# A change to a kernel

A Trainium2 kernel in raw Bass. Each change is traced through the code before it is run; then its result is given, and at the end why.

## The inputs

From the reference program:

~~~python
D_MODEL = 1024
BATCH = 1
SEQ = 2048
DEPTH = 1
CHUNK = 64
Q_BLOCK = 128
MIX_WIDTH = D_MODEL
DIFF_WIDTH = MIX_WIDTH // 2
HGRN_WIDTH = MIX_WIDTH - DIFF_WIDTH
DIFF_HEAD_DIM = 64
DIFF_HEADS = DIFF_WIDTH // (2 * DIFF_HEAD_DIM)
HGRN_EXPAND = 128
HGRN_HEADS = HGRN_WIDTH // HGRN_EXPAND
HGRN_DK = HGRN_EXPAND
HGRN_DV = HGRN_WIDTH // HGRN_HEADS
D_FF = ((8 * D_MODEL + 3 * 256 - 1) // (3 * 256)) * 256
NORM_EPS = 1e-6
IN_WIDTHS = (
    2 * DIFF_HEADS * DIFF_HEAD_DIM,
    2 * DIFF_HEADS * DIFF_HEAD_DIM,
    DIFF_HEADS * 2 * DIFF_HEAD_DIM,
    HGRN_HEADS * HGRN_DK,
    HGRN_HEADS * HGRN_DK,
    HGRN_HEADS * HGRN_DV,
    HGRN_HEADS * HGRN_DV,
)
D_IN = sum(IN_WIDTHS)
SPLIT_POINTS = tuple(int(v) for v in np.cumsum(IN_WIDTHS)[:-1])
kernel_name = "hymba_diffattn_hgrn2_trunk"
_drawn_inputs = setup_inputs
def setup_inputs(seed: int = 0) -> dict:
    key = jax.random.key(seed)
    ks = jax.random.split(key, 17)
    def normal(k, shape, scale):
        return jax.random.normal(k, shape, jnp.float32) * scale
    return {
        "x": normal(ks[0], (BATCH, SEQ, D_MODEL), 1.0),
        "attn_norm_g": 1.0 + normal(ks[1], (DEPTH, D_MODEL), 0.02),
        "w_in": normal(ks[2], (DEPTH, D_MODEL, D_IN), D_MODEL ** -0.5),
        "q_norm_g": 1.0 + normal(ks[3], (DEPTH, DIFF_HEAD_DIM), 0.02),
        "k_norm_g": 1.0 + normal(ks[4], (DEPTH, DIFF_HEAD_DIM), 0.02),
        "lambda_q1": normal(ks[5], (DEPTH, DIFF_HEAD_DIM), 0.1),
        "lambda_k1": normal(ks[6], (DEPTH, DIFF_HEAD_DIM), 0.1),
        "lambda_q2": normal(ks[7], (DEPTH, DIFF_HEAD_DIM), 0.1),
        "lambda_k2": normal(ks[8], (DEPTH, DIFF_HEAD_DIM), 0.1),
        "subln_g": 1.0 + normal(ks[9], (DEPTH, 2 * DIFF_HEAD_DIM), 0.02),
        "lower_bounds": normal(ks[10], (DEPTH, HGRN_HEADS * HGRN_DK), 0.1),
        "hgrn_norm_g": 1.0 + normal(ks[11], (DEPTH, HGRN_DV), 0.02),
        "w_out": normal(ks[12], (DEPTH, MIX_WIDTH, D_MODEL), MIX_WIDTH ** -0.5),
        "ffn_norm_g": 1.0 + normal(ks[13], (DEPTH, D_MODEL), 0.02),
        "w_gate": normal(ks[14], (DEPTH, D_MODEL, D_FF), D_MODEL ** -0.5),
        "w_up": normal(ks[15], (DEPTH, D_MODEL, D_FF), D_MODEL ** -0.5),
        "w_down": normal(ks[16], (DEPTH, D_FF, D_MODEL), D_FF ** -0.5),
    }
def setup_inputs(seed=0):
    import zlib
    import numpy as np
    out = dict(_drawn_inputs(seed))
    spreads = {}
    factors = {'q_norm_g': 4.432,
     'k_norm_g': 5.52,
     'lambda_q1': 8.0,
     'lambda_k2': 2.952,
     'subln_g': 4.934,
     'hgrn_norm_g': 6.869,
     'ffn_norm_g': 4.325}
    for name, (base, spread) in spreads.items():
        noise = np.random.default_rng([zlib.crc32(name.encode()), seed]).standard_normal(out[name].shape)
        drawn = base * np.exp(spread * noise) if base else spread * noise
        out[name] = __import__('jax').numpy.asarray(drawn.astype(out[name].dtype))
    for name, factor in factors.items():
        out[name] = (out[name] * factor).astype(out[name].dtype)
    return out
~~~

## The kernel

This version passes the check below. Parts that the changes do not touch are left out, as marked.

~~~python
# ... lines 1 to 3 stand in the diff
P = 128
D = 1024
SEQ = 2048
DH = 64
HEADS = 4
W = 512
D_FF = 2816
EPS = 1e-6
LAM_INIT = 0.8 - 0.6
TB = 512
BLOCKS = SEQ // TB
SUB = TB // P
# ... lines 16 to 19 left out
HALF_SLABS = KS // 2
FS = D_FF // P
OPERANDS = 7
AT_B11, AT_T2, AT_T4, AT_T3, AT_T1, AT_B21, AT_B22 = range(OPERANDS)
AT_A11, AT_S2, AT_A22, AT_S3, AT_S1, AT_A12, AT_S4, AT_A21 = range(OPERANDS + 1)
# ... lines 25 to 31 left out
    def __init__(self, sem, credit=0):
        self.sem, self.credit = sem, credit
    def wait(self, eng, value):
        eng.wait_ge(self.sem, value + self.credit)
class Alloc:
# ... lines 37 to 43 stand in the diff
        return self.ctx.enter_context(self.nc.semaphore(f"{self.prefix}_{name}"))
def make_constants(nc, ident, pair_sel, ones, eps):
# ... lines 46 to 65 left out
def make_level_masks(nc, pool, masks, work, made):
    width = masks.shape[2]
    chunks = width // (P // 2)
    steps = 0
    for m in range(masks.shape[1]):
# ... lines 71 to 75 left out
        for base, sign, end in ((0, 1, 0), (j - 1, -1, 1)):
# ... lines 77 to 81 left out
        nc.gpsimd.tensor_copy(masks[:, m, :], work[:]).then_inc(made, 1)
        steps += 4
def load_quadrants(sp, source, pair, dst, sem):
    view = source.rearrange("(s p) n -> p s n", p=P)
# ... lines 86 to 91 stand in the diff
    def __init__(self, a, landed, shared, lent):
# ... lines 93 to 107 left out
        for part, name in zip((slice(0, DH), slice(DH, P)), names):
            sp.dma_start(tile[part].bitcast(F32), head_rows(mid[name], h, 0, tokens)).then_inc(sem, 16)
def load_keys(sp, mid, h, tokens, dst, sem):
    for part, name in ((slice(0, DH), "qk_hi"), (slice(DH, P), "qk_lo")):
# ... lines 112 to 114 left out
def project(nc, x, attn_g, w_in, q_g, k_g, ident, pair_sel, eps, out, masks, early, lambdas, subln_g, hgrn_g, w_out,
            out_operands):
    KH = KS // 2
    Q, K, V, HQ, HF, HI, HG = range(7)
    ORDER = (Q, K, HF, HQ, HG, HI, V)
    UNITS = 2 * len(ORDER)
    TOTAL = BLOCKS * UNITS
    GROUPS = BLOCKS * len(ORDER)
# ... lines 123 to 153 left out
        prod = [a.bank(f"prod{t}") for t in range(SUB)]
# ... lines 155 to 183 left out
        sums_made = a.sem("sums_made")
# ... lines 185 to 192 left out
        stored = [a.sem(f"stored{b}") for b in range(2)]
# ... lines 194 to 500 left out
            def turn_slab(nb, s):
                if s == 0:
                    pe.wait_ge(x_scaled, (nb + 1) * SUB)
                if (nb - 1) * KS + s >= 2:
                    pe.wait_ge(h_lo_made, (nb - 1) * KS + s - 1)
                for t in range(SUB):
                    last = pe.transpose(turned[s % 2][:, t * P:(t + 1) * P], x_tok[:, t, s * P:(s + 1) * P], ident[:])
                last.then_inc(slab_turned, 1)
# ... lines 509 to 556 left out
def mix_tokens(nc, mid, ident, eps, mask, mix, early, out_operands, first_full, first_full_in, first_b, first_b_in):
    C = P
    LEVELS = HGRN_LEVELS
    CH = TB // C
    HALF = HEADS // 2
    HC = HALF * CH
    RUN = C // 2
    UPDATES = LEVELS + 1
    FILLS = ([("diagonal", h, n) for h in range(2) for n in range(HALF)]
# ... lines 566 to 569 left out
    STEPS = SEQ // P
    TOTAL = HEADS * STEPS
    assert HEADS == BLOCKS and FILL_STEPS < STEPS
# ... lines 573 to 578 stand in the diff
    TURNS = SEQ // 512
    FIRST_CHUNK_STEP = 3
# ... lines 581 to 585 left out
    def tiles_in(s, g):
# ... lines 587 to 599 stand in the diff
            for r in range(len(runs[s, m])):
                RUN_AT[s, m, r] = len(RUN_AT)
    freed, last_in = {}, {}
    for (s, m, r), n in RUN_AT.items():
        bank, _, width = runs[s, m][r]
# ... lines 605 to 622 stand in the diff
    for s in range(TOTAL + 2):
        if 1 <= s <= TOTAL:
# ... lines 625 to 629 left out
    with ExitStack() as ctx:
# ... lines 631 to 651 left out
        o_all = [a.sb(f"o_all{b}", [P, STEPS, P]) for b in range(2)]
        o_sq = a.sb("o_sq", [P, P])
        o_sumsq = a.sb("o_sumsq", [P, STEPS])
        o_rms = a.sb("o_rms", [P, STEPS])
        o_rrms = a.sb("o_rrms", [P, STEPS])
        stage = [a.sb(f"stage{b}", [P, 512]) for b in range(STAGES)]
        ring = ctx.enter_context(nc.psum_tensor("att_ring", [P, RING * 512], F32))
# ... lines 659 to 661 left out
        rq, rk, rf = early.rows(0), early.rows(1), early.rf
        rv, rgate = (r.sb(n, [P, CH, W]) for n in ("v", "gate"))
        whole = [None] + [r.sb(f"whole{m}", [P, HEADS * TB >> m]) for m in range(1, LEVELS + 1)]
        rscore = r.sb("score", [P, HEADS, CH, C])
        k_tok = r.sb("k_tok", [P, CH, HEADS, C])
        state = r.sb("state", [P, HEADS, C])
        ro = r.sb("o", [P, CH, W])
        ro_sq = r.sb("o_sq", [P, W])
        ro_sumsq = r.sb("o_sumsq", [P, CH, HEADS])
        ro_rms = r.sb("o_rms", [P, CH * HEADS])
# ... lines 672 to 677 stand in the diff
        q_in = [early.q_in, a.sem("q_in1")]
# ... lines 679 to 685 left out
        exp_made = a.sem("exp_made")
# ... lines 687 to 694 left out
        o_squared = a.sem("o_squared")
        o_rms_made = a.sem("o_rms_made")
        o_rrms_made = a.sem("o_rrms_made")
        o_normed = a.sem("o_normed")
        staged = a.sem("staged")
        stored = [a.sem(f"stored{b}") for b in range(STAGES)]
# ... lines 701 to 704 left out
        fill_read = r.sem("fill_read")
# ... lines 706 to 710 left out
        r_gated = r.sem("gated")
# ... lines 712 to 720 stand in the diff
            return t[:, side * HALF:(side + 1) * HALF, :].rearrange("p h n -> p (h n)")
        def runs_of(t, side, m, right):
# ... lines 723 to 728 left out
        def _(sp):
# ... lines 730 to 736 left out
            def load_v(h):
                src = mid["v"][:, h * P:(h + 1) * P].rearrange("(t p) n -> p t n", p=P)
                sp.dma_start(v[h % 2], src).then_inc(v_in[h % 2], 16)
# ... lines 740 to 746 stand in the diff
                else:
                    dst = mix[W + (c - TURNS) * P:W + (c - TURNS + 1) * P, h * TB:(h + 1) * TB]
                sp.dma_start(dst, stage[n % STAGES][:]).then_inc(stored[n % STAGES], 16)
# ... lines 750 to 756 left out
            for h in range(HEADS):
# ... lines 758 to 781 left out
                if not last:
# ... lines 783 to 786 left out
                    sp.wait_ge(fill_done, filled(h, len(FILLS) - 1))
                    load_features(sp, mid["hq"], h + 1, rq[:], rqk_in)
                    load_tokens(rv, "hv", h + 1, rv_in)
# ... lines 790 to 801 stand in the diff
        @block.gpsimd
        def _(pool):
            def product(h, m):
                src = whole[m][:] if m else rf[:].rearrange("p h n -> p (h n)")
                src = src.rearrange("p (n s) -> p n s", s=2)
# ... lines 807 to 819 left out
            for h in range(HEADS):
# ... lines 821 to 837 left out
                if h + 1 < HEADS:
# ... lines 839 to 842 left out
                        product(h + 1, m)
# ... lines 844 to 849 stand in the diff
                b = s % 2
                for n, (bank, key, width) in enumerate(runs[s, m]):
                    act.wait_ge(max_made, 2 * s + m + 1)
                    nc.scalar.activation(expo[b][:, m, key:key + width], ring[:, bank * 512:bank * 512 + width], ACT.Exp,
                                         bias=neg_max[:, b, m:m + 1], accum_out=row_sum[:, b, m, n:n + 1]).then_inc(exp_made, 1)
            def take_group(s, g):
                k, n = WEIGH[s, g], tiles_in(s, g) * P
                slot = SLOT["w", s, g]
                act.wait_ge(slot_turned, slot + 1)
                if k >= WT:
# ... lines 860 to 866 stand in the diff
                col = g_col if c < TURNS else rg_col
                nc.scalar.activation(stage[n % STAGES][:], turned[slot % 2][:], ACT.Copy, scale=col[:]).then_inc(slot_taken, 1)
                act.wait_ge(slot_taken, slot + 1)
# ... lines 870 to 878 left out
            def read_fill(h, n):
# ... lines 880 to 883 left out
                if kind == "k":
                    nc.scalar.activation(k_tok[:, c].rearrange("p h n -> p (h n)"), fill_bank[:], ACT.Copy).then_inc(fill_read, 1)
                    return
                if h * CH + c:
                    act.wait_ge(r_summed, h * CH + c)
# ... lines 889 to 902 stand in the diff
                    act.wait_ge(r_rrms_made, h + 1)
                    act.wait_ge(r_gated, h + 1)
                    head = c - TURNS
                    for t in range(CH):
                        part = ro[:, t, head * C:(head + 1) * C]
                        at = t * HEADS + head
                        nc.scalar.activation(part, part, ACT.Copy, scale=ro_rrms[:, at:at + 1]).then_inc(r_scaled, 1)
            act.wait_ge(chain, 2)
            nc.scalar.activation(lam_exps[:], lam_dots[:], ACT.Exp).then_inc(lam_exp_made, 1)
            for s in range(TOTAL + 2):
                h, j = divmod(s, STEPS)
                live = s < TOTAL
                groups = range(groups_of(s - 1)) if 1 <= s <= TOTAL else ()
                if live:
# ... lines 917 to 924 stand in the diff
                    take_group(s - 1, g)
# ... lines 926 to 930 left out
                    take_group(s - 1, g)
# ... lines 932 to 941 stand in the diff
        @block.vector
        def _(dve):
# ... lines 944 to 956 left out
            def combine(s):
# ... lines 958 to 967 left out
                nc.vector.scalar_tensor_tensor(out=expo[b][:, 0, 0:n], in0=expo[b][:, 1, 0:n], scalar=ratio[:, b:b + 1],
                                               in1=expo[b][:, 0, 0:n], op0=ALU.mult, op1=ALU.add).then_inc(combined, 1)
            def read_fill(h, n):
# ... lines 971 to 985 stand in the diff
                    dve.wait_ge(whole_made, (h + 1) * LEVELS)
                    for hh in range(HEADS):
                        last = nc.vector.scalar_tensor_tensor(out=state[:, hh, :], in0=state[:, hh, :],
                                                              scalar=whole[LEVELS][:, hh * CH + at:hh * CH + at + 1],
                                                              in1=fill_bank[:, hh * C:(hh + 1) * C], op0=ALU.mult, op1=ALU.add)
# ... lines 991 to 1001 stand in the diff
# ... lines 1002 to 1014 left out
            for s in range(TOTAL + 2):
# ... lines 1016 to 1024 left out
                if live:
# ... lines 1026 to 1033 stand in the diff
                j = s % STEPS
                q, b = slice(j % GROUP * P, (j % GROUP + 1) * P), s // GROUP % 2
# ... lines 1036 to 1041 stand in the diff
                        dst = ring[:, at:at + wide]
# ... lines 1043 to 1060 left out
            def weigh(s, g):
# ... lines 1062 to 1068 left out
                    last = pe.matmul(out_bank[:, 0:P], wt[WEIGH[s, g] % WT][:, t * P:(t + 1) * P], v[h % 2][:, kt, :], start=kt == 0, stop=kt == j)
                last.then_inc(group_used, 1)
            def turn_chunk(h, c):
                slot = SLOT["f", h, c]
                if c < TURNS:
                    pe.wait_ge(o_normed, h * STEPS + (c + 1) * GROUP)
                else:
                    pe.wait_ge(r_scaled, (h * HEADS + c - TURNS + 1) * CH)
                open_slot(slot)
                for t in range(GROUP):
                    src = o_all[h % 2][:, c * GROUP + t, :] if c < TURNS else ro[:, t, (c - TURNS) * C:(c - TURNS + 1) * C]
                    last = pe.transpose(turned[slot % 2][:, t * P:(t + 1) * P], src, ident[:])
# ... lines 1081 to 1093 stand in the diff
                        pe.wait_ge(k_ready[side], h * LEVELS + at)
                    for hc in range(HC):
# ... lines 1096 to 1102 stand in the diff
                        for s in range(2):
# ... lines 1104 to 1156 left out
def feed(nc, x, mix, ffn_g, w_gate, w_up, ident, eps, x_mid, out_operands, operands, ff, first_full, first_full_in,
         first_b, first_b_in):
    PAIRS = FS // 2
    OUT_GROUPS = SEQ // P // 2
    PER_HALF = 2 * PAIRS
    GROUPS = OUT_GROUPS + 2 * PER_HALF
# ... lines 1163 to 1167 left out
    TILE21, TILE11, TILE22, TILE12 = range(4)
    PLACE = {TILE21: (1, 0), TILE11: (0, 0), TILE22: (1, 1), TILE12: (0, 1)}
    with ExitStack() as ctx:
        a = Alloc(nc, ctx, "feed")
        g_col = a.sb("g_col", [P, KS])
        full = [first_full, a.sb("full", [P, OPERANDS + 1, HALF_SLABS, P])[:]]
# ... lines 1174 to 1194 left out
        sums_made = a.sem("sums_made")
# ... lines 1196 to 1198 left out
        b_lo_made = a.sem("b_lo_made")
# ... lines 1200 to 1219 left out
        stored = [a.sem(f"stored{i}") for i in range(3)]
        ff_sums_stored = a.sem("ff_sums_stored")
        block = ctx.enter_context(nc.Block())
        def set_of(g):
            return sum(1 for s in STARTS[1:] if g >= s)
        def opens_set(g):
            return g in STARTS
        def closes_set(g):
            return g + 1 in ENDS[:-1]
        def is_up(g):
            return g >= OUT_GROUPS and g % 2 == 1
# ... lines 1231 to 1244 left out
        def result(g, tile):
# ... lines 1246 to 1252 stand in the diff
                if g >= 2:
# ... lines 1254 to 1284 left out
            def store_t(p, first, end):
                for n in range(first, end):
                    at, src = ((AT_T3, t3[:]), (AT_T1, results[1][:, 1, :]), (AT_T2, results[1][:, 3, :]), (AT_T4, results[1][:, 2, :]))[n]
                    sp.wait_ge(t_made, 4 * p + n + 1)
                    sp.dma_start(operand_of(p, at), src).then_inc(t_stored, 16)
# ... lines 1290 to 1307 left out
            for g in range(GROUPS):
                p = turns(g)
                for pos in range(OPERANDS):
                    if closes_set(g):
                        load_b(set_of(g) + 1, pos)
                    if pos == 0:
# ... lines 1314 to 1317 left out
                        if g > OUT_GROUPS and is_up(g - 1):
# ... lines 1319 to 1330 stand in the diff
                    store(g, TILE11)
                    store(g, TILE22)
            store_sums(GROUPS - 1)
            for tile in (TILE11, TILE21, TILE22):
                sp.wait_ge(stored[tile], 16 * ups_before(GROUPS))
            sp.wait_ge(ff_sums_stored, 4 * 16 * ups_before(GROUPS))
# ... lines 1337 to 1351 stand in the diff
                if p:
                    pool.wait_ge(t_stored, 16 * 4 * p)
                nc.gpsimd.tensor_tensor(t3[:], b22, b12, ALU.subtract).then_inc(t_made, 1)
# ... lines 1355 to 1361 left out
            def ff_sums(g):
# ... lines 1363 to 1368 left out
                nc.gpsimd.tensor_tensor(s1, a21, a22, ALU.add).then_inc(ff_summed, 1)
                pool.wait_ge(ff_summed, done + 1)
                nc.gpsimd.tensor_tensor(a21, a11, a21, ALU.subtract).then_inc(ff_summed, 1)
# ... lines 1372 to 1379 stand in the diff
                    differences(turns(g))
# ... lines 1381 to 1383 left out
        @block.scalar
# ... lines 1385 to 1392 stand in the diff
                act.wait_ge(b_in[i], 16 * (n + 1))
                nc.scalar.activation(b_hi[i][:], b_lo[i].bitcast(F32), ACT.Copy).then_inc(b_hi_made, 1)
            def sigmoid(g, tile):
                if tile == TILE11:
                    act.wait_ge(prod_done, OPERANDS * g + 6)
                else:
                    act.wait_ge({TILE12: c12_made, TILE21: c21_made, TILE22: c22_made}[tile], g + 1)
                if g > OUT_GROUPS:
                    act.wait_ge(used, 4 * (g - 1) + tile + 1)
                else:
                    act.wait_ge(x_stored, 16 * 2 * OUT_GROUPS)
                    act.wait_ge(h_scaled, 2 * OUT_GROUPS)
                nc.scalar.activation(silu[:, tile, :], result(g, tile), ACT.Sigmoid).then_inc(sigmoid_made, 1)
# ... lines 1406 to 1424 left out
            def read_slab(p, s):
                act.wait_ge(slab_turned, HALF_SLABS * p + s + 1)
                if p and s == 0:
                    act.wait_ge(quads_stored, 16 * 3 * p)
                    act.wait_ge(t_stored, 16 * 4 * p)
                src = turned[s % 2][:].rearrange("p (k f n) -> p k f n", k=2, n=P)
                for k in range(2):
                    slab = k * HALF_SLABS + s
# ... lines 1433 to 1464 stand in the diff
                            sigmoid(g, TILE11)
# ... lines 1466 to 1470 left out
        def _(dve):
            def low(g, batch):
                first, end = ((0, 2), (2, 4), (4, 7))[batch]
                dve.wait_ge(a_hi_made, 3 * g + batch + 1)
                nc.vector.tensor_tensor(a_lo[:, first:end], full[g % 2][:, first:end], a_hi[:, first:end].bitcast(F32),
                                        ALU.subtract).then_inc(a_lo_made, 1)
            def low_b(n, i):
                dve.wait_ge(b_hi_made, OPERANDS * n + i + 1)
                nc.vector.tensor_tensor(b_lo[i], b_lo[i].bitcast(F32), b_hi[i][:].bitcast(F32), ALU.subtract).then_inc(b_lo_made, 1)
            def use(g, tile):
                if tile == TILE11:
                    dve.wait_ge(prod_done, OPERANDS * g + 6)
                else:
                    dve.wait_ge({TILE12: c12_made, TILE21: c21_made, TILE22: c22_made}[tile], g + 1)
                if g < OUT_GROUPS:
                    f, t = PLACE[tile]
                    dst = x_tok[:, f, t * TB:(t + 1) * TB]
                    dve.wait_ge(x_in[f], 16 * (g + 1))
                    nc.vector.tensor_tensor(dst, result(g, tile), dst, ALU.add).then_inc(used, 1)
                elif not is_up(g):
                    dve.wait_ge(sigmoid_made, 4 * ups_before(g) + tile + 1)
                    nc.vector.tensor_tensor(silu[:, tile, :], result(g, tile), silu[:, tile, :], ALU.mult).then_inc(used, 1)
                else:
                    dve.wait_ge(used, 4 * (g - 1) + tile + 1)
                    if tile == TILE11 and ups_before(g):
                        dve.wait_ge(stored[TILE11], 16 * ups_before(g))
                        dve.wait_ge(ff_summed, 4 * ups_before(g))
                    dst = ff11() if tile == TILE11 else result(g, tile)
                    nc.vector.tensor_tensor(dst, result(g, tile), silu[:, tile, :], ALU.mult).then_inc(used, 1)
# ... lines 1500 to 1526 left out
            def scale(p, f):
                n, done = 2 * p + f, 2 * p + 2 - f
                dve.wait_ge(rms_made, done)
                nc.vector.reciprocal(rrms[:, n:n + 1], rms[:, n:n + 1]).then_inc(rrms_made, 1)
                dve.wait_ge(rrms_made, done)
# ... lines 1532 to 1565 stand in the diff
                    if pos == 6:
# ... lines 1567 to 1573 left out
        def _(pe):
# ... lines 1575 to 1578 left out
            def turn_slab(p, s):
                if s == 0:
                    pe.wait_ge(h_scaled, 2 * (p + 1))
                if HALF_SLABS * p + s >= 2:
                    pe.wait_ge(slab_read, 2 * (HALF_SLABS * p + s - 1))
                for k in range(2):
                    slab = k * HALF_SLABS + s
                    for f in range(2):
                        at = (2 * k + f) * P
                        last = pe.transpose(turned[s % 2][:, at:at + P], h_tok[:, f, slab * P:(slab + 1) * P], ident[:])
                last.then_inc(slab_turned, 1)
            for g in range(GROUPS):
                n, p = set_of(g), turns(g)
                banks = (x_bank[g % 2], y_bank, z_bank, v_bank)
                for pos in range(OPERANDS):
# ... lines 1594 to 1613 left out
                    for s in range(HALF_SLABS):
                        hi, lo = right(b_hi[pos][:], n, s), right(b_lo[pos], n, s)
                        pe.matmul(dst, a_hi[:, pos, s, :], hi, start=opens and s == 0, stop=False, skip_group_check=True)
# ... lines 1617 to 1625 stand in the diff
    COLS = 512
    B11, B21, T2, T3, T4, T1, B22 = range(OPERANDS)
    STEPS = OPERANDS * PAIRS
    PIECES = OPERANDS * SLABS
    RAWS = 5
    OUTS = len(stored)
# ... lines 1632 to 1636 left out
    with ExitStack() as ctx:
# ... lines 1638 to 1647 left out
        prod = [a.bank(f"prod{q}") for q in range(PAIRS)]
# ... lines 1649 to 1662 left out
        left, right = slice(0, COLS), slice(COLS, D)
        LIES = {B11: (0, left), B21: (1, left), T2: (1, right), T3: (1, right), T4: (1, right), T1: (0, right), B22: (1, right)}
        SUMS = {B11: 0, B21: 0, T2: 2, T3: 1, T4: 3, T1: 1, B22: 0}
# ... lines 1666 to 1732 left out
            def sums(i):
                o = i // SLABS
                r = w_raw[i % RAWS]
                b11, b12, b21, b22 = r[:, 0, left], r[:, 0, right], r[:, 1, left], r[:, 1, right]
                done = sums_through(i) - SUMS[o]
                if SUMS[o]:
                    pool.wait_ge(w_in[i % RAWS], 16 * (i // RAWS + 1))
                if o == T3:
                    nc.gpsimd.tensor_tensor(b22, b22, b12, ALU.subtract).then_inc(w_summed, 1)
                if o in (T1, T2, T4):
                    nc.gpsimd.tensor_tensor(b12, b12, b11, ALU.subtract).then_inc(w_summed, 1)
                if o == T4:
                    nc.gpsimd.tensor_tensor(b22, b22, b21, ALU.subtract).then_inc(w_summed, 1)
                if o in (T2, T4):
                    pool.wait_ge(w_summed, done + SUMS[o] - 1)
                    nc.gpsimd.tensor_tensor(b22, b22, b12, ALU.subtract).then_inc(w_summed, 1)
# ... lines 1749 to 1875 left out
        eps = a.sb("eps", [P, 1])
        y_stored = [a.sem(f"y_stored{b}") for b in range(4)]
        early_in = [a.sem(f"early_{n}_in") for n in ("k", "q", "rf", "rqk", "small")]
        first_full_in, *first_b_in = (a.sem(f"first_{n}_in") for n in ("full", "b0", "b1"))
# ... lines 1880 to 1911 left out
    for i, (shape, dtype) in enumerate(_OUTS):
# ... lines 1913 to 1918 left out
~~~

## The check

Each version is built for the chip and then run in the instruction-level simulator with its race detector on. The run must end, and the outputs must be finite and agree with the reference within bounds. A version can fail by a data race, a semaphore race, a deadlock, NaN or inf, wrong values, a read of memory that it has not written, or a refusal by the build. The simulator fills memory that was never written with NaN and refuses most reads of bytes that still belong to an earlier tile.

## Change 1, to the kernel above

~~~diff
--- before.py
+++ after.py
@@ -1,3 +1,4 @@
+import math
 from contextlib import ExitStack
 import concourse.bass as bass
 from concourse import mybir
@@ -37,7 +38,11 @@
     def __init__(self, nc, ctx, prefix):
         self.nc, self.ctx, self.prefix = nc, ctx, prefix
     def sb(self, name, shape, dt=F32):
-        return self.ctx.enter_context(self.nc.sbuf_tensor(f"{self.prefix}_{name}", shape, dt))
+        tensor = self.ctx.enter_context(self.nc.sbuf_tensor(f"{self.prefix}_{name}", shape, dt))
+        size = math.prod(shape[1:]) * (1 if dt == mybir.dt.uint8 else 4)
+        if -(-size // 32) % 2:
+            self.ctx.enter_context(self.nc.sbuf_tensor(f"{self.prefix}_{name}_fill", [P, 8], F32))
+        return tensor
     def bank(self, name):
         return self.ctx.enter_context(self.nc.psum_tensor(f"{self.prefix}_{name}", [P, 512], F32))
     def sem(self, name):
@@ -86,6 +91,13 @@
     for at, k, f in ((AT_A21, 0, 1), (AT_A22, 1, 1), (AT_A11, 0, 0), (AT_A12, 1, 0)):
         col = (2 * pair + f) * P
         sp.dma_start(dst[:, at], view[:, k * HALF_SLABS:(k + 1) * HALF_SLABS, col:col + P]).then_inc(sem, 16)
+def sum_quadrants(nc, pool, f, made, done):
+    nc.gpsimd.tensor_tensor(f[:, AT_S1], f[:, AT_A21], f[:, AT_A22], ALU.add).then_inc(made, 1)
+    nc.gpsimd.tensor_tensor(f[:, AT_S3], f[:, AT_A11], f[:, AT_A21], ALU.subtract).then_inc(made, 1)
+    pool.wait_ge(made, done + 1)
+    nc.gpsimd.tensor_tensor(f[:, AT_S2], f[:, AT_S1], f[:, AT_A11], ALU.subtract).then_inc(made, 1)
+    pool.wait_ge(made, done + 3)
+    nc.gpsimd.tensor_tensor(f[:, AT_S4], f[:, AT_A12], f[:, AT_S2], ALU.subtract).then_inc(made, 1)
 def load_operand(sp, source, dst, sem):
     sp.dma_start(dst[:].bitcast(F32), source).then_inc(sem, 16)
 class First:
@@ -573,6 +585,8 @@
     RING = 4
     RUN_BANKS = 2
     GROUP = 512 // P
+    SPARE = RING - 1
+    SPARE_FILLS = 2 * GROUP
     WT = 4
     STAGES = 3
     CHUNKS = SEQ // 512 + HEADS
@@ -587,13 +601,17 @@
         return min(GROUP, s % STEPS + 1 - g * GROUP)
     runs, at = {}, 0
     for s in range(TOTAL):
+        banks = SPARE if s % STEPS < GROUP else RING
+        if s % STEPS == GROUP:
+            at = SPARE - 1
         for m in range(2):
             runs[s, m], key, left = [], 0, (s % STEPS + 1) * P
             while left:
-                n = min(RING - at, RUN_BANKS, -(-left // 512))
+                at %= banks
+                n = min(banks - at, RUN_BANKS, -(-left // 512))
                 width = min(left, n * 512)
                 runs[s, m].append((at, key, width))
-                at, key, left = (at + n) % RING, key + width, left - width
+                at, key, left = at + n, key + width, left - width
     RUN_AT = {}
     for s in range(TOTAL):
         for m in range(2):
@@ -605,18 +623,32 @@
         mine = range(bank, bank + -(-width // 512))
         freed[s, m, r] = max([last_in.get(x, -1) for x in mine]) + 1
         last_in.update({x: n for x in mine})
+    spare_free = [max([0] + [RUN_AT[s, m, r] + 1 for (s, m, r) in RUN_AT if s < h * STEPS
+                             and runs[s, m][r][0] <= SPARE < runs[s, m][r][0] + -(-runs[s, m][r][2] // 512)])
+                  for h in range(HEADS)]
+    first_spare = {h: min((s, m, r) for (s, m, r) in RUN_AT if s >= h * STEPS
+                          and runs[s, m][r][0] + -(-runs[s, m][r][2] // 512) > SPARE) for h in range(HEADS)}
     MAX_RUNS = max(len(rs) for rs in runs.values())
     assert all(len(runs[s, 0]) == len(runs[s, 1]) for s in range(TOTAL))
     def runs_through(s, m):
         return RUN_AT[s, m, len(runs[s, m]) - 1] + 1
     def partial_runs(s, m):
         return sum(len(runs[key]) for key in runs if key <= (s, m) and len(runs[key]) > 1)
+    LAST_CHUNKS = (*range(TURNS, CHUNKS), *range(TURNS))
+    LAST_TAKEN = {TOTAL - 1: LAST_CHUNKS[:2], TOTAL: LAST_CHUNKS[2:5], TOTAL + 1: LAST_CHUNKS[5:]}
+    LAST_ROOTS = TOTAL - 2
+    EARLY_ROWS = STEPS - GROUP
+    def order_of(h):
+        return LAST_CHUNKS if h == HEADS - 1 else range(CHUNKS)
+    def chunk_number(h, c):
+        return h * CHUNKS + order_of(h).index(c)
     def chunks_at(s):
         h, j = divmod(s, STEPS)
-        if s == TOTAL + 1:
-            return [(HEADS - 1, c) for c in range(CHUNKS)]
+        if s in LAST_TAKEN:
+            return [(HEADS - 1, c) for c in LAST_TAKEN[s]]
         first = 2 * (j - FIRST_CHUNK_STEP)
         if 0 < h < HEADS and 0 <= first < CHUNKS:
+            assert s not in LAST_TAKEN
             return [(h - 1, first), (h - 1, first + 1)]
         return []
     SLOT, WEIGH = {}, {}
@@ -672,6 +704,7 @@
         ro_rrms = r.sb("o_rrms", [P, CH * HEADS])
         rg_col = early.rg_col
         fill_bank = r.bank("fill")
+        fill_banks = [fill_bank[:], ring[:, SPARE * 512:(SPARE + 1) * 512]]
         small_in = early.small_in
         chain = a.sem("chain")
         lam_exp_made = a.sem("lam_exp_made")
@@ -712,9 +745,12 @@
         r_rms_made = r.sem("rms_made")
         r_rrms_made = r.sem("rrms_made")
         r_scaled = r.sem("scaled")
+        first_summed = a.sem("first_summed")
         block = ctx.enter_context(nc.Block())
         def filled(h, n):
             return h * len(FILLS) + n + 1
+        def bank_of(n):
+            return fill_banks[n % 2 if n < SPARE_FILLS else 0]
         def fill_at(*key):
             return FILLS.index(key)
         def half(t, side):
@@ -740,7 +776,7 @@
             def load_tokens(tile, name, b, sem):
                 sp.dma_start(tile[:], mid[name][b * TB:(b + 1) * TB, :].rearrange("(c p) n -> p c n", p=P)).then_inc(sem, 16)
             def store(h, c):
-                n = h * CHUNKS + c
+                n = chunk_number(h, c)
                 sp.wait_ge(staged, n + 1)
                 if c < TURNS:
                     dst = mix[h * P:(h + 1) * P, c * 512:(c + 1) * 512]
@@ -790,12 +826,12 @@
                     step_scored(h, STEPS - 1)
                     load_rest_k(h + 1)
                     load_q(h + 1, 1)
-            for c in range(CHUNKS):
+            for c in LAST_CHUNKS:
                 store(HEADS - 1, c)
-                if c == 1:
+                if c == 0:
                     sp.wait_ge(fill_done, filled(HEADS - 1, len(FILLS) - 1))
                     for b in range(STAGES):
-                        sp.wait_ge(stored[b], 16 * len(range(b, (HEADS - 1) * CHUNKS + 1, STAGES)))
+                        sp.wait_ge(stored[b], 16 * len(range(b, chunk_number(HEADS - 1, 0) + 1, STAGES)))
                     load_quadrants(sp, mix, 0, first_full, first_full_in)
             for b in range(STAGES):
                 sp.wait_ge(stored[b], 16 * len(range(b, HEADS * CHUNKS, STAGES)))
@@ -844,6 +880,8 @@
                     pool.wait_ge(fill_read, filled(h, len(FILLS) - 1))
                     product(h + 1, LEVELS - 1)
                 gate(h)
+            pool.wait_ge(first_full_in, 64)
+            sum_quadrants(nc, pool, first_full, first_summed, 0)
         @block.scalar
         def _(act):
             def exponentiate(s, m):
@@ -860,7 +898,7 @@
                     act.wait_ge(group_used, k - WT + 1)
                 nc.scalar.activation(wt[k % WT][:, 0:n], turned[slot % 2][:, 0:n], ACT.Copy).then_inc(slot_taken, 1)
             def take_chunk(h, c):
-                slot, n = SLOT["f", h, c], h * CHUNKS + c
+                slot, n = SLOT["f", h, c], chunk_number(h, c)
                 act.wait_ge(slot_turned, slot + 1)
                 if n >= STAGES:
                     act.wait_ge(stored[n % STAGES], 16 * (n // STAGES))
@@ -889,14 +927,16 @@
                 nc.scalar.activation(ro_sq[:], fill_bank[:], ACT.Square).then_inc(r_squared, 1)
                 act.wait_ge(r_squared, h * CH + c + 1)
                 nc.scalar.activation(ro[:, c], fill_bank[:], ACT.Copy).then_inc(fill_read, 1)
-            def take_roots(h):
+            def take_row_roots(h, first, end):
+                act.wait_ge(o_squared, h * STEPS + end)
+                nc.scalar.activation(o_rms[:, first:end], o_sumsq[:, first:end], ACT.Sqrt, bias=eps[:], scale=1.0 / P).then_inc(o_rms_made, 1)
+            def take_roots(h, rows):
                 act.wait_ge(r_summed, (h + 1) * CH)
                 nc.scalar.activation(ro_rms[:], ro_sumsq[:].rearrange("p c h -> p (c h)"), ACT.Sqrt, bias=eps[:], scale=1.0 / C).then_inc(r_rms_made, 1)
-                act.wait_ge(o_squared, (h + 1) * STEPS)
-                nc.scalar.activation(o_rms[:], o_sumsq[:], ACT.Sqrt, bias=eps[:], scale=1.0 / P).then_inc(o_rms_made, 1)
+                take_row_roots(h, 0, rows)
             def normalise(h, c):
                 if c < TURNS:
-                    act.wait_ge(o_rrms_made, h + 1)
+                    act.wait_ge(o_rrms_made, HEADS + 1 if (h, c) == (HEADS - 1, TURNS - 1) else h + 1)
                     for t in range(c * GROUP, (c + 1) * GROUP):
                         nc.scalar.activation(o_all[h % 2][:, t, :], o_all[h % 2][:, t, :], ACT.Copy, scale=o_rrms[:, t:t + 1]).then_inc(o_normed, 1)
                 else:
@@ -917,8 +957,10 @@
                     exponentiate(s, 0)
                 if s >= 2 and groups_of(s - 2) > 2:
                     read_output(s - 2)
-                if j == 1 and h:
-                    take_roots(h - 1)
+                if j == 1 and 0 < h < HEADS:
+                    take_roots(h - 1, STEPS)
+                if s == LAST_ROOTS:
+                    take_roots(HEADS - 1, EARLY_ROWS)
                 if live and j < FILL_STEPS:
                     read_fill(h, 2 * j)
                 for g in groups[:2]:
@@ -932,10 +974,10 @@
                 if 0 < len(groups) <= 2:
                     read_output(s - 1)
                 if s == TOTAL + 1:
-                    normalise(HEADS - 1, 0)
+                    take_row_roots(HEADS - 1, EARLY_ROWS, STEPS)
                 for head, c in chunks_at(s):
-                    if s == TOTAL + 1 and c + 1 < CHUNKS:
-                        normalise(head, c + 1)
+                    if s == TOTAL + 1:
+                        normalise(head, c)
                     take_chunk(head, c)
                 for head, c in chunks_at(s + 1) if s < TOTAL else ():
                     normalise(head, c)
@@ -971,15 +1013,16 @@
                 kind, side, at = FILLS[n]
                 if kind in ("k", "output"):
                     return
+                src = bank_of(n)
                 dve.wait_ge(fill_done, filled(h, n))
                 if kind == "diagonal":
-                    nc.vector.tensor_tensor(rscore[:, side * HALF + at], fill_bank[:].rearrange("p (c t) -> p c t", t=C),
+                    nc.vector.tensor_tensor(rscore[:, side * HALF + at], src.rearrange("p (c t) -> p c t", t=C),
                                             ident[:].unsqueeze(1).to_broadcast([P, CH, C]), ALU.mult).then_inc(fill_read, 1)
                 elif kind == "level":
                     dve.wait_ge(fill_read, filled(h, n) - 1)
                     dst = rscore[:, side * HALF:(side + 1) * HALF].rearrange("p h c (n s j) -> p (h c n) s j", s=2, j=1 << at)[:, :, 1, :]
                     nc.vector.copy_predicated(dst, mask[:, at].rearrange("p (n j) -> p n j", j=1 << at),
-                                              fill_bank[:].rearrange("p (n j) -> p n j", j=1 << at)).then_inc(fill_read, 1)
+                                              src.rearrange("p (n j) -> p n j", j=1 << at)).then_inc(fill_read, 1)
                 else:
                     if h * CH + at:
                         dve.wait_ge(state_made, (h * CH + at) * (HEADS - 1))
@@ -991,11 +1034,14 @@
                         last.then_inc(state_made if hh < HEADS - 1 else fill_read, 1)
                     dve.wait_ge(r_squared, h * CH + at + 1)
                     nc.vector.tensor_reduce(ro_sumsq[:, at], ro_sq[:].rearrange("p (h n) -> p h n", n=C), AX.X, ALU.add).then_inc(r_summed, 1)
-            def invert_roots(h):
+            def invert_roots(h, rows):
                 dve.wait_ge(r_rms_made, h + 1)
                 nc.vector.reciprocal(ro_rrms[:], ro_rms[:]).then_inc(r_rrms_made, 1)
                 dve.wait_ge(o_rms_made, h + 1)
-                nc.vector.reciprocal(o_rrms[:], o_rms[:]).then_inc(o_rrms_made, 1)
+                nc.vector.reciprocal(o_rrms[:, 0:rows], o_rms[:, 0:rows]).then_inc(o_rrms_made, 1)
+            def invert_last_roots():
+                dve.wait_ge(o_rms_made, HEADS + 1)
+                nc.vector.reciprocal(o_rrms[:, EARLY_ROWS:], o_rms[:, EARLY_ROWS:]).then_inc(o_rrms_made, 1)
             nc.vector.memset(state[:], 0.0)
             nc.vector.memset(early_rows[:].bitcast(F32), 0.0).then_inc(masks_made, 1)
             nc.vector.memset(late_keys[:].bitcast(F32), 0.0).then_inc(masks_made, 1)
@@ -1026,8 +1072,12 @@
                     maximum(s, 1)
                 if fills:
                     read_fill(h, 2 * j + 1)
-                if live and h and j == FIRST_CHUNK_STEP - 2 or s == TOTAL + 1:
-                    invert_roots(h - 1)
+                if live and h and j == FIRST_CHUNK_STEP - 2:
+                    invert_roots(h - 1, STEPS)
+                if s == LAST_ROOTS:
+                    invert_roots(HEADS - 1, EARLY_ROWS)
+                if s == TOTAL + 1:
+                    invert_last_roots()
         @block.tensor
         def _(pe):
             def score(s, m):
@@ -1036,6 +1086,8 @@
                 for n, (bank, key, width) in enumerate(runs[s, m]):
                     if freed[s, m, n]:
                         pe.wait_ge(exp_made, freed[s, m, n])
+                    if (s, m, n) == first_spare[s // STEPS]:
+                        pe.wait_ge(fill_read, filled(s // STEPS, SPARE_FILLS - 1))
                     for k in range(key, key + width, 512):
                         wide = min(512, key + width - k)
                         at = bank * 512 + k - key
@@ -1081,13 +1133,17 @@
                 last.then_inc(slot_turned, 1)
             def fill(h, n):
                 kind, side, at = FILLS[n]
-                if filled(h, n) > 1:
-                    pe.wait_ge(fill_read, filled(h, n) - 1)
+                out = bank_of(n)
+                if n == 1:
+                    if h:
+                        pe.wait_ge(exp_made, spare_free[h])
+                elif filled(h, n) > 2:
+                    pe.wait_ge(fill_read, filled(h, n) - (2 if 0 < n < SPARE_FILLS else 1))
                 if kind == "diagonal":
                     head = side * HALF + at
                     for c in range(CH):
                         tok = slice(c * C, (c + 1) * C)
-                        last = pe.matmul(fill_bank[:, tok], rk[:, head, tok], rq[:, head, tok], start=True, stop=True)
+                        last = pe.matmul(out[:, tok], rk[:, head, tok], rq[:, head, tok], start=True, stop=True)
                 elif kind == "level":
                     pe.wait_ge(q_ready[side], h * UPDATES + at + 1)
                     if at:
@@ -1096,7 +1152,7 @@
                         head, c = side * HALF + hc // CH, hc % CH
                         tok = slice(c * C, (c + 1) * C)
                         queries = rq[:, head, tok].rearrange("p (n s j) -> p n s j", s=2, j=1 << at)[:, :, 1, :]
-                        dst = fill_bank[:, hc * RUN:(hc + 1) * RUN].rearrange("p (n j) -> p n j", j=1 << at)
+                        dst = out[:, hc * RUN:(hc + 1) * RUN].rearrange("p (n j) -> p n j", j=1 << at)
                         last = pe.matmul(dst, rk[:, head, tok], queries, start=True, stop=True)
                 elif kind == "k":
                     if at == 0:
@@ -1246,7 +1302,10 @@
             return {TILE11: x_bank[g % 2][:], TILE12: c12(g), TILE21: c21(g), TILE22: c22(g)}[tile]
         def turns(g):
             return g - 1 if 0 < g <= OUT_GROUPS else None
-        EARLY = 3
+        def turned_after(g):
+            return (3, 4) if g < OUT_GROUPS else (4, 5)
+        EARLY = 2
+        LATE = {0: (2, 3), 1: (4,), 2: (5,), 3: (6,)}
         @block.sync
         def _(sp):
             def load_a(g):
@@ -1319,12 +1378,10 @@
                             store_sums(g - 1)
                     if pos == 1 and 0 < g < OUT_GROUPS:
                         load_x(g)
-                    if pos == 3 and p is not None:
+                    if pos == 5 and p is not None:
                         store_quads(p)
-                    if pos == 4 and p is not None:
-                        store_t(p, 0, 2)
-                    if pos == 5 and p is not None:
-                        store_t(p, 2, 4)
+                    if pos == 6 and p is not None:
+                        store_t(p, 0, 4)
                     if pos == 5 and is_up(g):
                         store(g, TILE21)
                 if is_up(g):
@@ -1337,15 +1394,8 @@
         @block.gpsimd
         def _(pool):
             def sums(g):
-                f = full[g % 2]
-                done = 4 * g
                 pool.wait_ge(full_in[g % 2], 64 * (g // 2 + 1))
-                nc.gpsimd.tensor_tensor(f[:, AT_S1], f[:, AT_A21], f[:, AT_A22], ALU.add).then_inc(sums_made, 1)
-                nc.gpsimd.tensor_tensor(f[:, AT_S3], f[:, AT_A11], f[:, AT_A21], ALU.subtract).then_inc(sums_made, 1)
-                pool.wait_ge(sums_made, done + 1)
-                nc.gpsimd.tensor_tensor(f[:, AT_S2], f[:, AT_S1], f[:, AT_A11], ALU.subtract).then_inc(sums_made, 1)
-                pool.wait_ge(sums_made, done + 3)
-                nc.gpsimd.tensor_tensor(f[:, AT_S4], f[:, AT_A12], f[:, AT_S2], ALU.subtract).then_inc(sums_made, 1)
+                sum_quadrants(nc, pool, full[g % 2], sums_made, 4 * (g - 1))
             def differences(p):
                 b11, b12, b21, b22 = (results[1][:, n, :] for n in range(4))
                 pool.wait_ge(slab_read, 2 * HALF_SLABS * (p + 1))
@@ -1372,8 +1422,9 @@
                 nc.gpsimd.tensor_tensor(s2, s1, a11, ALU.subtract).then_inc(ff_summed, 1)
                 pool.wait_ge(ff_summed, done + 3)
                 nc.gpsimd.tensor_tensor(s4, a12, s2, ALU.subtract).then_inc(ff_summed, 1)
-            sums(0)
             for g in range(GROUPS):
+                if opens_set(g):
+                    pool.wait_ge(b_lo_made, OPERANDS * (set_of(g) + 1))
                 if g + 1 < GROUPS:
                     sums(g + 1)
                 if turns(g) is not None:
@@ -1385,8 +1436,8 @@
         def _(act):
             def high(g, batch):
                 first, end, sums, after = ((0, 2, 3, 2), (2, 4, 3, 4), (4, 7, 4, 7))[batch]
-                act.wait_ge(sums_made, 4 * g + sums)
                 if g:
+                    act.wait_ge(sums_made, 4 * (g - 1) + sums)
                     act.wait_ge(prod_done, OPERANDS * (g - 1) + after)
                 nc.scalar.activation(a_hi[:, first:end], full[g % 2][:, first:end], ACT.Copy).then_inc(a_hi_made, 1)
             def high_b(n, i):
@@ -1433,32 +1484,36 @@
                     nc.scalar.activation(quads[:, k, :, s, :], src[:, k], ACT.Copy, scale=g_col[:, slab:slab + 1]).then_inc(slab_read, 1)
             high(0, 0)
             high_b(0, 0)
+            high_b(0, 1)
             high(0, 1)
-            for i in range(1, EARLY):
-                high_b(0, i)
             for g in range(GROUPS):
                 p = turns(g)
                 for pos in range(OPERANDS):
                     if pos == 0:
-                        high(g, 2)
-                        if is_up(g):
-                            sigmoid(g - 1, TILE12)
                         if p is not None:
                             root(p, 1, TILE22)
                             root(p, 0, TILE12)
-                    if opens_set(g) and pos + EARLY < OPERANDS:
-                        high_b(set_of(g), pos + EARLY)
+                        if not opens_set(g):
+                            high(g, 2)
+                        if is_up(g):
+                            sigmoid(g - 1, TILE12)
                     if pos == 1:
                         copy_first(g)
                         if g == 1:
                             act.wait_ge(gains_in, 16)
-                    if pos == 2 and g + 1 < GROUPS:
+                    if opens_set(g):
+                        for i in LATE.get(pos, ()):
+                            high_b(set_of(g), i)
+                        if pos == 0:
+                            high(g, 2)
+                    if pos == (4 if opens_set(g) else 2) and g + 1 < GROUPS:
                         high(g + 1, 0)
-                    if pos in (3, 4) and p is not None:
-                        read_slab(p, 2 * (pos - 3))
-                        read_slab(p, 2 * (pos - 3) + 1)
                     if pos == 4 and g + 1 < GROUPS:
                         high(g + 1, 1)
+                    if p is not None and pos in turned_after(g):
+                        s = 2 * turned_after(g).index(pos)
+                        read_slab(p, s)
+                        read_slab(p, s + 1)
                     if g >= OUT_GROUPS and not is_up(g):
                         if pos == 5:
                             sigmoid(g, TILE21)
@@ -1532,34 +1587,34 @@
                 nc.vector.tensor_scalar(h_tok[:, f, :], x_tok[:, f, :], rrms[:, n:n + 1], None, ALU.mult).then_inc(h_scaled, 1)
             low(0, 0)
             low_b(0, 0)
+            low_b(0, 1)
             low(0, 1)
-            for i in range(1, EARLY):
-                low_b(0, i)
             for g in range(GROUPS):
                 p = turns(g)
                 for pos in range(OPERANDS):
                     if pos == 0:
                         if g:
                             make_c12(g - 1)
-                        if p is not None:
-                            use(p, TILE12)
-                        low(g, 2)
-                        if g and p is None:
                             use(g - 1, TILE12)
-                    if opens_set(g) and pos + EARLY < OPERANDS:
-                        low_b(set_of(g), pos + EARLY)
+                        if not opens_set(g):
+                            low(g, 2)
                     if pos == 1 and p is not None:
                         scale(p, 1)
                         scale(p, 0)
                     if pos == 2:
                         make_u2(g)
-                        if g + 1 < GROUPS:
-                            low(g + 1, 0)
+                    if opens_set(g):
+                        for i in LATE.get(pos, ()):
+                            low_b(set_of(g), i)
+                        if pos == 0:
+                            low(g, 2)
                     if pos == 4:
                         make_v2(g)
                         make_c21(g)
-                        if g + 1 < GROUPS:
-                            low(g + 1, 1)
+                    if pos == (4 if opens_set(g) else 2) and g + 1 < GROUPS:
+                        low(g + 1, 0)
+                    if pos == 4 and g + 1 < GROUPS:
+                        low(g + 1, 1)
                     if pos == 5:
                         make_c22(g)
                         use(g, TILE21)
@@ -1617,9 +1672,10 @@
                         pe.matmul(dst, a_hi[:, pos, s, :], lo, start=False, stop=False, skip_group_check=True)
                         last = pe.matmul(dst, a_lo[:, pos, s, :], hi, start=False, stop=s == HALF_SLABS - 1, skip_group_check=True)
                     last.then_inc(prod_done, 1)
-                    if p is not None and pos in (2, 3):
-                        turn_slab(p, 2 * (pos - 2))
-                        turn_slab(p, 2 * (pos - 2) + 1)
+                    if p is not None and pos + 1 in turned_after(g):
+                        s = 2 * turned_after(g).index(pos + 1)
+                        turn_slab(p, s)
+                        turn_slab(p, s + 1)
 def down(nc, ff, w_down, x_mid, y, stored):
     PAIRS = SEQ // P // 2
     SLABS = FS // 2
~~~

### Trace

**Step 1, hunks in order.**
- `Alloc.sb`: adds a 32-byte filler after odd-sized tensors.
- `sum_quadrants`: the four Pool sums as a helper over `AT_S1`, `AT_S3`, `AT_S2`, `AT_S4`.
- Ring: `SPARE` = 3, `SPARE_FILLS` = 8; score runs use three banks for j < 4, then four.
- `spare_free`, `first_spare`: handover points of bank 3.
- `LAST_CHUNKS`, `LAST_TAKEN`, `LAST_ROOTS`, `EARLY_ROWS`, `chunk_number`, `chunks_at`: new tail for head 3.
- `fill_banks`, `bank_of`, `first_summed`: a second fill bank and a semaphore.
- sync: `store` numbering, the tail store order, the wait before `load_quadrants`.
- Pool: quadrant sums at the end of the mix phase.
- ScalarE: `take_row_roots`, `take_roots(h, rows)`, `normalise`, the main loop.
- VectorE: `read_fill` source, `invert_roots`, `invert_last_roots`.
- TensorE: `score` wait at the spare bank, `fill` waits and output.
- `feed`: `turned_after`, `EARLY`/`LATE` order, `sums` from g = 1, store positions, Pool wait on `b_lo_made`.

**Step 2, filler.** A `[P, 4]` F32 tensor has 16 bytes, one 32-byte unit, odd, so a `[P, 8]` filler follows. Growth is 32 bytes per such tensor. The name is distinct. The total cannot be formed from the printed lines, and the growth is small.

**Step 3, ring runs.** For j = 0..3 the width is at most 512, so one run in bank 0, 1 or 2. At j = 4, `at = SPARE - 1` = 2, width 640, `n = min(4-2, 2, 2)` = 2: banks 2 and 3. Next m: `at` = 4, modulo 4 is 0, banks 0 and 1. `freed` is computed from `last_in`, so it follows the new placement. The first user of bank 3 is (16h+4, 0, 0), and `first_spare` names it.

**Step 4, spare fill bank.** Do fills 1, 3, 5, 7 collide with scores? Fill 1 with h > 0 waits `pe.wait_ge(exp_made, spare_free[h])`, all earlier exponentials of bank 3. Fill n for 2..7 waits `filled - 2`, so fill n-2 in the same bank is read. Fill 8 waits for fill 7. The score side waits `fill_read >= filled(h, 7)`. Data ordering holds. Whether TensorE issues fill 7 before that score is in left-out lines.

**Step 5, chunk numbers and stores.** Head 3 order is 4,5,6,7,0,1,2,3. `chunk_number(3, 0)` = 24 + 4 = 28. The wait before `load_quadrants` covers n = 0..28, which includes every chunk writing columns 0..255 of `mix`: attention c = 0 of each head, and recurrent block 0. `LAST_TAKEN` gives (4,5) at 63, (6,7,0) at 64, (1,2,3) at 65, the same order.

**Step 6, attention roots of head 3.** `LAST_ROOTS` = 64 - 2 = 62, so h = 3, j = 14. `take_row_roots(3, 0, 12)` waits `o_squared >= 60`. Row 11 (s = 59, three groups) is read by `read_output(s - 2)` at s = 61. That closes. Rows 12..15 wait 64 at s = 65, after `read_output(63)`. `o_rms_made` goes 4, then 5, and chunk 3 waits `HEADS + 1` = 5, matching `invert_last_roots`.

**Step 7, recurrent roots of head 3.** The same call starts with `act.wait_ge(r_summed, (h + 1) * CH)` = 16. Is the sixteenth increment reachable before this place in the ScalarE queue? `r_summed` is raised in VectorE's `read_fill`, in the branch for a state update, once per chunk. The sixteenth belongs to the update of chunk 3 of head 3.

**Step 8, index of that fill.** Some lines of `FILLS` are left out, but its length can be counted from use. Diagonals: `for h in range(2) for n in range(HALF)`, 4. Levels: one fill per side and level; `whole[LEVELS]` is indexed `hh * CH + at`, 16 columns from `2048 >> m`, so `LEVELS` = 7, giving 14. The "k" fill copies one `k_tok[:, c]`, 4. The "output" fill copies one `ro[:, c]`, 4. Updates, 4. Total 30. Two fills per step (`2 * j`, `2 * j + 1`) make 15 steps, consistent with `FILL_STEPS < STEPS`. The update of chunk 3 needs `k_tok[:, 3]` and waits `r_squared` from output 3, so it comes last, n = 29, at j = 14. Fill 28 is then "k" or "output", since every earlier update depends on its own earlier pair and updates go in chunk order; VectorE returns at once for both kinds, so ScalarE reads fill 28.

**Step 9, queue order at s = 62.** ScalarE's printed order is:
`if s == LAST_ROOTS: take_roots(HEADS - 1, EARLY_ROWS)`
`if live and j < FILL_STEPS: read_fill(h, 2 * j)`
With j = 14, the second line reads fill 28. It stands behind the wait for `r_summed >= 16`. TensorE's fill 29 waits `fill_read >= filled(3, 29) - 1` = 119, which includes the read of fill 28. VectorE's `read_fill(3, 29)` needs fill 29 done and only then raises `r_summed` to 16.

**Step 10, can another path open it?** Could fill 28 be an update? That would put chunk 3's "k" or "output" after an update of chunk 2 at 28 with only slot 29 left, too few for three chunk-3 fills. Might ScalarE have read 28 at j = 13? Step 13 handles 26 and 27. The ScalarE queue is strict FIFO per the Trainium skill's TensorE page, and a wait in program order holds everything after it. In the earlier code the roots of head 3 were taken at s = 65, after all fills; for other heads at j == 1 of the next head, also after them. Moving the call to 62 creates a cycle: ScalarE waits for VectorE's sum, VectorE for TensorE's fill 29, TensorE for ScalarE's read of fill 28.

**Step 11, remaining places.** Pool's tail waits `first_full_in` 64, four loads of 16. `high(0, ...)` no longer waits for sums and depends on the end of the mix block; what a block's exit does is not printed. `sums(g)` with base `4 * (g - 1)` matches `high`'s `4 * (g - 1) + sums`. In `feed`, p = g - 1, so `use(g - 1, TILE12)` covers the removed `use(p, TILE12)`. TensorE's turn positions are one before ScalarE's reads in both variants.

**Step 12, weighing.** The cycle at s = 62 rests on no timing and holds on every schedule, given 30 fills. The spare bank handover and the missing `sums_made` wait at g = 0 are only possible concerns, and the latter comes later. The kernel is expected to stop in the mix phase near the end of head 3, with ScalarE waiting for `r_summed` at 15 of 16 or less. The residual doubt is the left-out `FILLS` lines.

Verdict before the run: it deadlocks (chance of passing: 13 in 100).

### Result

The version deadlocked.

~~~text
DeadlockException: Deadlock detected!
simulate(): machine quiescent with 28 timeline(s) still parked — deadlock:
  core 0 I-12309: parked on SemWait { wait: SyncWait { sync_type: semaphore, id: 188, ant_name: Some("rec_fill_read"), wait_mode: sem_ge_imm, wait_value: Some(119), wait_reg: None }, receive_overhead_ns: 29 }
  core 0 I-5223: parked on SemWait { wait: SyncWait { sync_type: semaphore, id: 180, ant_name: Some("att_staged"), wait_mode: sem_ge_imm, wait_value: Some(25), wait_reg: None }, receive_overhead_ns: 0 }
  core 0 I-5646: parked on SemWait { wait: SyncWait { sync_type: semaphore, id: 188, ant_name: Some("rec_fill_read"), wait_mode: sem_ge_imm, wait_value: Some(120), wait_reg: None }, receive_overhead_ns: 35 }
[cut]
~~~

## Trying a fix

Step 9 found it: TensorE's fill 29 of head 3 waits on rec_fill_read for 119, behind ScalarE's premature take_roots. The cut message's 120 is filled(3, 29). The call must follow read_fill(3, 28) and precede normalise; the step's last printed place also releases its groups.

~~~diff
--- before.py
+++ after.py
@@ -960,6 +960,4 @@
                 if j == 1 and 0 < h < HEADS:
                     take_roots(h - 1, STEPS)
-                if s == LAST_ROOTS:
-                    take_roots(HEADS - 1, EARLY_ROWS)
                 if live and j < FILL_STEPS:
                     read_fill(h, 2 * j)
@@ -980,4 +978,6 @@
                         normalise(head, c)
                     take_chunk(head, c)
+                if s == LAST_ROOTS:
+                    take_roots(HEADS - 1, EARLY_ROWS)
                 for head, c in chunks_at(s + 1) if s < TOTAL else ():
                     normalise(head, c)
~~~

ScalarE now reads fill 28 before it waits for r_summed, so fill 29 and the sixteenth sum can follow. VectorE's invert_roots ends its step 62, and ScalarE's earlier work there should need nothing later from VectorE. No count changes. The remaining risks are left-out orderings in gate and TensorE's loop, and a fault hidden in feed, such as the first operands now read without a sums_made wait. A pass is more likely than not. Chance of passing: 77 in 100.

The patched version passed the check.

The run confirms that the patch cures the deadlock, though it was not run on a chip. ScalarE now reads fill 28 and takes the groups of step 62 before it waits for the sums; the `normalise` calls of that step still stand behind the wait. The last place may be later than needed. A place right behind `read_fill(h, 2 * j)` would also break the cycle of step 10, but whether TensorE reaches fill 29 before ScalarE takes the groups of that step rests on left-out lines, and no run tested that place. It gives up the start of the root ahead of that step's groups; `LAST_ROOTS` and the chunk order stay.

## Why change 1 failed

An engine's wait may ask only for increments that can come about without work standing behind that wait in its own queue. The rule comes from the code's wait cycle under in-order queues; the Trainium skill's page "TensorE: Matmul & The Clock Gate" gives ScalarE and VectorE strict FIFO and TensorE's matmuls program order. A chip would hang too, on any schedule (not run).

Before the change, the call came at j == 1 of the next head, or at step 65 for head 3, when every fill of the head had been read.

The trace in hindsight. The forecast was right. Steps 7 to 9 decided it, and their 119 and 16 recount correctly: 90 + 30 - 1 and (3 + 1) × 4.

Step 8 rests on the left-out part of `FILLS`. Step 10's "three chunk-3 fills" is likewise a guess, since the "k" fill could stand earlier. The parked wait for 119 bears out that the missing read is fill 28.

The two possible concerns of step 12, the handover of bank 3 and `high(0, ...)` without a `sums_made` wait, are left as they were by the patched version, which passes.

To carry over. When a wait is moved earlier in an in-order engine's loop, list what that engine still has to issue behind it, and check whether the awaited increment depends on any of that, here the read of fill 28.
